# Explicit TensorE issue order for the closing products of the blocked output projections (`step_on` and `out_products`)

A Trainium2 kernel in Tile, reviewed for correctness before it was run.

## The reference

~~~python
import jax, jax.numpy as jnp
from jax import lax
import numpy as np
D_MODEL = 1024
BATCH = 1
SEQ = 1024
DEPTH = 2
N_HEADS_A = 8
HEAD_DIM_A = 64
KV_LATENT = 256
IDX_HEADS = 8
IDX_DIM = 64
TOPK_MAX = 256
Q_BLOCK = 128
SSM_D_INNER = 1024
SSM_HEADS = 16
SSM_HEAD_DIM = SSM_D_INNER // SSM_HEADS
SSM_GROUPS = 2
SSM_STATE = 128
SSM_CONV = 4
SSM_CHUNK = 128
SC_WIDTH = D_MODEL
SC_CONV = 3
D_FF = -(-8 * D_MODEL // (3 * 256)) * 256
EPS = 1e-6
A_SIZES = (N_HEADS_A * HEAD_DIM_A, KV_LATENT, IDX_HEADS * IDX_DIM, IDX_DIM, IDX_HEADS)
B_SIZES = (SSM_D_INNER, SSM_D_INNER + 2 * SSM_GROUPS * SSM_STATE, SSM_HEADS)
D_IN_EVEN = sum(A_SIZES) + sum(B_SIZES)
D_OUT_EVEN = N_HEADS_A * HEAD_DIM_A + SSM_D_INNER
kernel_name = "hybrid_dsa_ssd_shortconv_trunk"
def _rmsnorm(x, w):
    xf = x.astype(jnp.float32)
    y = xf * lax.rsqrt(jnp.mean(xf * xf, axis=-1, keepdims=True) + EPS)
    return y.astype(x.dtype) * w
def _split(h, sizes):
    cuts = [int(c) for c in np.cumsum(sizes)[:-1]]
    return jnp.split(h, cuts, axis=-1)
def _causal_dwconv(x, w):
    K = w.shape[0]
    return lax.conv_general_dilated(
        x, w[:, None, :], window_strides=(1,), padding=[(K - 1, 0)],
        dimension_numbers=("NWC", "WIO", "NWC"), feature_group_count=x.shape[-1])
def _dsa_attention(q, ckv, iq, ik, iw, w_uk, w_uv):
    b, S, _ = q.shape
    topk = min(TOPK_MAX, S // 4)
    nb = S // Q_BLOCK
    qb = jnp.moveaxis(q.reshape(b, nb, Q_BLOCK, N_HEADS_A, HEAD_DIM_A), 1, 0)
    iqb = jnp.moveaxis(iq.reshape(b, nb, Q_BLOCK, IDX_HEADS, IDX_DIM), 1, 0)
    iwb = jnp.moveaxis(iw.reshape(b, nb, Q_BLOCK, IDX_HEADS), 1, 0) * (IDX_HEADS ** -0.5)
    t0s = jnp.arange(nb, dtype=jnp.int32) * Q_BLOCK
    s_pos = jnp.arange(S, dtype=jnp.int32)
    def block(args):
        q_blk, iq_blk, iw_blk, t0 = args
        t_pos = t0 + jnp.arange(Q_BLOCK, dtype=jnp.int32)
        causal = s_pos[None, :] <= t_pos[:, None]
        il = jnp.einsum('bthd,bsd->bths', iq_blk, ik) * (IDX_DIM ** -0.5)
        score = jnp.einsum('bths,bth->bts', jax.nn.relu(il), iw_blk)
        score = jnp.where(causal[None], score, -jnp.inf)
        _, sel = lax.top_k(score, topk)
        c_sel = jax.vmap(lambda c, i: c[i])(ckv, sel)
        q_lat = jnp.einsum('bthd,hdc->bthc', q_blk, w_uk)
        logits = jnp.einsum('bthc,btkc->bthk', q_lat, c_sel).astype(jnp.float32) * (HEAD_DIM_A ** -0.5)
        valid = sel <= t_pos[None, :, None]
        logits = jnp.where(valid[:, :, None, :], logits, -jnp.inf)
        p = jax.nn.softmax(logits, axis=-1).astype(c_sel.dtype)
        o_lat = jnp.einsum('bthk,btkc->bthc', p, c_sel)
        o = jnp.einsum('bthc,hcd->bthd', o_lat, w_uv)
        return o.reshape(b, Q_BLOCK, N_HEADS_A * HEAD_DIM_A)
    out = lax.map(block, (qb, iqb, iwb, t0s))
    return jnp.moveaxis(out, 0, 1).reshape(b, S, N_HEADS_A * HEAD_DIM_A)
def _ssd_chunked(xs, dt, A, Bm, Cm):
    b, S, h, p = xs.shape
    g, n = Bm.shape[2], Bm.shape[3]
    r = h // g
    L = SSM_CHUNK
    c = S // L
    a = (dt * A).reshape(b, c, L, g, r)
    xdt = (xs * dt[..., None]).reshape(b, c, L, g, r, p)
    Bc = Bm.reshape(b, c, L, g, n)
    Cc = Cm.reshape(b, c, L, g, n)
    a_cs = jnp.cumsum(a, axis=2)
    tri = jnp.tril(jnp.ones((L, L), dtype=bool))
    seg = a_cs[:, :, :, None] - a_cs[:, :, None, :]
    decay = jnp.exp(jnp.where(tri[:, :, None, None], seg, -jnp.inf))
    cb = jnp.einsum('bclgn,bcsgn->bclsg', Cc, Bc)
    y_diag = jnp.einsum('bclsgr,bcsgrp->bclgrp', cb[..., None] * decay, xdt)
    decay_end = jnp.exp(a_cs[:, :, -1:] - a_cs)
    states = jnp.einsum('bclgn,bclgr,bclgrp->bcgrpn', Bc, decay_end, xdt)
    chunk_decay = jnp.exp(a_cs[:, :, -1])
    def step(hs, inp):
        dec, st = inp
        return hs * dec[..., None, None] + st, hs
    _, prev = lax.scan(step, jnp.zeros_like(states[:, 0]),
                       (jnp.moveaxis(chunk_decay, 1, 0), jnp.moveaxis(states, 1, 0)))
    prev = jnp.moveaxis(prev, 0, 1)
    y_off = jnp.einsum('bclgn,bcgrpn,bclgr->bclgrp', Cc, prev, jnp.exp(a_cs))
    return (y_diag + y_off).reshape(b, S, h, p)
def _mamba2(z, xbc, dt, conv_w, conv_b, dt_bias, A_log, D, norm_w):
    b, S, _ = z.shape
    xbc = jax.nn.silu(_causal_dwconv(xbc, conv_w) + conv_b)
    xs, Bm, Cm = _split(xbc, (SSM_D_INNER, SSM_GROUPS * SSM_STATE, SSM_GROUPS * SSM_STATE))
    xs = xs.reshape(b, S, SSM_HEADS, SSM_HEAD_DIM)
    Bm = Bm.reshape(b, S, SSM_GROUPS, SSM_STATE)
    Cm = Cm.reshape(b, S, SSM_GROUPS, SSM_STATE)
    dt = jax.nn.softplus(dt + dt_bias)
    A = -jnp.exp(A_log)
    y = _ssd_chunked(xs, dt, A, Bm, Cm) + xs * D[:, None]
    y = y.reshape(b, S, SSM_D_INNER) * jax.nn.silu(z)
    y = _rmsnorm(y.reshape(b, S, SSM_GROUPS, SSM_D_INNER // SSM_GROUPS),
                 norm_w.reshape(SSM_GROUPS, SSM_D_INNER // SSM_GROUPS))
    return y.reshape(b, S, SSM_D_INNER)
def _parallel_mixer_layer(x, attn_norm, in_w, kv_norm, w_uk, w_uv, conv_w, conv_b,
                          dt_bias, A_log, D, ssm_norm, out_w):
    h = _rmsnorm(x, attn_norm) @ in_w
    q, ckv, iq, ik, iw, z, xbc, dt = _split(h, A_SIZES + B_SIZES)
    y_a = _dsa_attention(q, _rmsnorm(ckv, kv_norm), iq, ik, iw, w_uk, w_uv)
    y_b = _mamba2(z, xbc, dt, conv_w, conv_b, dt_bias, A_log, D, ssm_norm)
    return x + jnp.concatenate([y_a, y_b], axis=-1) @ out_w
def _short_conv_layer(x, norm_w, in_w, conv_w, out_w):
    h = _rmsnorm(x, norm_w) @ in_w
    gate_b, gate_c, v = _split(h, (SC_WIDTH, SC_WIDTH, SC_WIDTH))
    y = gate_b * _causal_dwconv(gate_c * v, conv_w)
    return x + y @ out_w
def _swiglu_ffn(x, norm_w, w_gate, w_up, w_down):
    h = _rmsnorm(x, norm_w)
    return x + (jax.nn.silu(h @ w_gate) * (h @ w_up)) @ w_down
def setup_inputs(seed: int = 0) -> dict:
    key = jax.random.key(seed)
    ks = jax.random.split(key, 32)
    def nrm(k, shape, fan_in):
        return jax.random.normal(k, shape, jnp.float32) * (fan_in ** -0.5)
    def gain(k, n):
        return 1.0 + 0.02 * jax.random.normal(k, (n,), jnp.float32)
    dt0 = jnp.exp(jax.random.uniform(ks[10], (SSM_HEADS,), jnp.float32, np.log(1e-3), np.log(1e-1)))
    return {
        "x": jax.random.normal(ks[0], (BATCH, SEQ, D_MODEL), jnp.float32),
        "l0_attn_norm": gain(ks[1], D_MODEL),
        "l0_in_w": nrm(ks[2], (D_MODEL, D_IN_EVEN), D_MODEL),
        "l0_kv_norm": gain(ks[3], KV_LATENT),
        "l0_w_uk": nrm(ks[4], (N_HEADS_A, HEAD_DIM_A, KV_LATENT), KV_LATENT),
        "l0_w_uv": nrm(ks[5], (N_HEADS_A, KV_LATENT, HEAD_DIM_A), KV_LATENT),
        "l0_conv_w": nrm(ks[6], (SSM_CONV, SSM_D_INNER + 2 * SSM_GROUPS * SSM_STATE), SSM_CONV),
        "l0_conv_b": 0.02 * jax.random.normal(ks[7], (SSM_D_INNER + 2 * SSM_GROUPS * SSM_STATE,), jnp.float32),
        "l0_dt_bias": dt0 + jnp.log(-jnp.expm1(-dt0)),
        "l0_A_log": jnp.log(jax.random.uniform(ks[8], (SSM_HEADS,), jnp.float32, 1.0, 16.0)),
        "l0_D": 1.0 + 0.1 * jax.random.normal(ks[9], (SSM_HEADS,), jnp.float32),
        "l0_ssm_norm": gain(ks[11], SSM_D_INNER),
        "l0_out_w": nrm(ks[12], (D_OUT_EVEN, D_MODEL), D_OUT_EVEN),
        "l0_ffn_norm": gain(ks[13], D_MODEL),
        "l0_w_gate": nrm(ks[14], (D_MODEL, D_FF), D_MODEL),
        "l0_w_up": nrm(ks[15], (D_MODEL, D_FF), D_MODEL),
        "l0_w_down": nrm(ks[16], (D_FF, D_MODEL), D_FF),
        "l1_conv_norm": gain(ks[17], D_MODEL),
        "l1_in_w": nrm(ks[18], (D_MODEL, 3 * SC_WIDTH), D_MODEL),
        "l1_conv_w": nrm(ks[19], (SC_CONV, SC_WIDTH), SC_CONV),
        "l1_out_w": nrm(ks[20], (SC_WIDTH, D_MODEL), SC_WIDTH),
        "l1_ffn_norm": gain(ks[21], D_MODEL),
        "l1_w_gate": nrm(ks[22], (D_MODEL, D_FF), D_MODEL),
        "l1_w_up": nrm(ks[23], (D_MODEL, D_FF), D_MODEL),
        "l1_w_down": nrm(ks[24], (D_FF, D_MODEL), D_FF),
        "final_norm": gain(ks[25], D_MODEL),
    }
def reference(x, l0_attn_norm, l0_in_w, l0_kv_norm, l0_w_uk, l0_w_uv, l0_conv_w, l0_conv_b,
              l0_dt_bias, l0_A_log, l0_D, l0_ssm_norm, l0_out_w, l0_ffn_norm, l0_w_gate,
              l0_w_up, l0_w_down, l1_conv_norm, l1_in_w, l1_conv_w, l1_out_w, l1_ffn_norm,
              l1_w_gate, l1_w_up, l1_w_down, final_norm):
    layers = (
        ((l0_attn_norm, l0_in_w, l0_kv_norm, l0_w_uk, l0_w_uv, l0_conv_w, l0_conv_b,
          l0_dt_bias, l0_A_log, l0_D, l0_ssm_norm, l0_out_w),
         (l0_ffn_norm, l0_w_gate, l0_w_up, l0_w_down)),
        ((l1_conv_norm, l1_in_w, l1_conv_w, l1_out_w),
         (l1_ffn_norm, l1_w_gate, l1_w_up, l1_w_down)),
    )
    for i in range(DEPTH):
        mix_p, ffn_p = layers[i]
        if i % 2 == 0:
            x = _parallel_mixer_layer(x, *mix_p)
        else:
            x = _short_conv_layer(x, *mix_p)
        x = _swiglu_ffn(x, *ffn_p)
    return _rmsnorm(x, final_norm)
_drawn_inputs = setup_inputs
def setup_inputs(seed=0):
    import zlib
    import numpy as np
    out = dict(_drawn_inputs(seed))
    spreads = {}
    factors = {'l0_kv_norm': 8.0,
     'l0_ssm_norm': 2.979,
     'l0_ffn_norm': 3.36,
     'l1_conv_norm': 2.775,
     'l1_ffn_norm': 5.833,
     'final_norm': 2.805}
    for name, (base, spread) in spreads.items():
        noise = np.random.default_rng([zlib.crc32(name.encode()), seed]).standard_normal(out[name].shape)
        drawn = base * np.exp(spread * noise) if base else spread * noise
        out[name] = __import__('jax').numpy.asarray(drawn.astype(out[name].dtype))
    for name, factor in factors.items():
        out[name] = (out[name] * factor).astype(out[name].dtype)
    return out
~~~

## The kernel before

This version passed the check below.

Parts that the change does not touch are left out, as marked.

~~~python
from contextlib import ExitStack, nullcontext
import concourse.bass as bass
import concourse.tile as tile
from concourse import mybir
from concourse.masks import make_identity
from concourse._compat import with_exitstack
F32 = mybir.dt.float32
F32R = mybir.dt.float32r
BF16 = mybir.dt.bfloat16
I32 = mybir.dt.int32
AF = mybir.ActivationFunctionType
ALU = mybir.AluOpType
PSUM = bass.MemoryType.PSUM
DRAM = bass.MemoryType.DRAM
P = 128
T = 1024
D = 1024
KT = D // P
HF = 512
FF = 2816
NF = FF // P
EPS = 1e-6
NH = 8
HD = 64
CKV = 256
TOPK = 256
NB = T // P
BIG = 3.0e38
NEG = -1.0e30
def f32(ap):
    return ap.bitcast(F32)
class WStream:
    def __init__(self, nc, pool, ahead):
        self.nc, self.pool, self.ahead = nc, pool, ahead
        self.specs, self.made, self.pos = [], [], 0
    def add(self, key, pieces, nk, ncol):
        self.specs.append((key, pieces, nk, ncol))
    def _emit(self, i):
        nc = self.nc
        key, pieces, nk, ncol = self.specs[i]
        raw = self.pool.tile([P, nk, ncol], F32, name=f"wr{i}", tag="wr", bufs=2)
        for off, ap in pieces:
            n = ap.shape[1]
            nc.sync.dma_start(raw[:, :, off:off + n], ap.rearrange("(k p) m -> p k m", p=P))
        hi = self.pool.tile([P, nk, ncol], F32R, name=f"wh{i}", tag="w", bufs=8)
        lo = self.pool.tile([P, nk, ncol], F32R, name=f"wl{i}", tag="w", bufs=8)
# ... lines 47 to 60 left out
class Steps:
# ... lines 62 to 65 left out
    def note(self, fn):
        self.fns.append((fn, None, False))
    def get(self):
        while len(self.made) < self.pos + self.ahead + 1 and self.nxt < len(self.fns):
            fn, test, real = self.fns[self.nxt]
            if test is not None and not test():
                break
            self.nxt += 1
# ... lines 74 to 80 left out
class Trunk:
    def __init__(self, ctx, tc, a, out):
        self.ctx, self.tc, self.nc, self.a, self.out = ctx, tc, tc.nc, a, out
        self.n = 0
        self.cp = ctx.enter_context(tc.tile_pool(name="const", bufs=1))
        self.wp = ctx.enter_context(tc.tile_pool(name="wpool", bufs=1))
        self.sp = ctx.enter_context(tc.tile_pool(name="spool", bufs=1))
        self.pp = ctx.enter_context(tc.tile_pool(name="psum", bufs=1, space=PSUM))
        self.dp = ctx.enter_context(tc.tile_pool(name="dram", bufs=1, space=DRAM))
# ... lines 90 to 102 left out
    def s(self, dt=F32, shape=(P, HF), nm="s"):
        return self.sp.tile(list(shape), dt, name=self.uid(nm), tag="s", bufs=32)
    def x_(self, dt=F32, nm="x"):
        return self.sp.tile([P, HF], dt, name=self.uid(nm), tag="x", bufs=4)
    def t(self, dt=F32, shape=(P, HF), nm="t", tag="t"):
        return self.tp.tile(list(shape), dt, name=self.uid(nm), tag=tag, bufs=self.TAGS[tag])
    def scope(self, **tags):
        if self.tstack is not None:
            self.tstack.close()
        self.tstack = self.ctx.enter_context(ExitStack())
        self.TAGS = tags
        self.tp = self.tstack.enter_context(self.tc.tile_pool(name=self.uid("tpool"), bufs=1))
    def c(self, shape, dt=F32, nm="c"):
        n = self.uid(nm)
        return self.cp.tile(list(shape), dt, name=n, tag=n)
    def sm(self, shape, dt=F32, nm="sm", bufs=3):
        return self.cp.tile(list(shape), dt, name=self.uid(nm), tag=nm, bufs=bufs)
    def ps(self, nm="ps"):
        return self.pp.tile([P, HF], F32, name=self.uid(nm), tag="ps", bufs=4)
    def mm(self, nm="mm"):
        return self.pp.tile([P, HF], F32, name=self.uid(nm), tag="mm", bufs=4)
    TKRATE = 3.0
    ORDER = mybir.DependencyInfo(mybir.DependencyClass.NoSync, mybir.DependencyReason.DATA)
    LNEXP = "natural_log_exp_and_others"
    def mm3(self, out, terms):
        n = len(terms)
        for i, ((ah, al), (bh, bl)) in enumerate(terms):
            self.nc.tensor.matmul(out, ah, bh, start=i == 0, stop=False)
            self.nc.tensor.matmul(out, ah, bl, start=False, stop=False)
            self.nc.tensor.matmul(out, al, bh, start=False, stop=i == n - 1)
    def tr(self, out, in_, start):
        k = in_.shape[0]
        self.nc.tensor.matmul(out, in_, self.ident[:k, :k], is_transpose=True, start=True, stop=True)
    def split(self, hi, lo, src, eng=None):
        self.nc.scalar.copy(hi, src)
# ... lines 138 to 182 left out
    def plan(self):
        a, w = self.a, self.w
        W = a["l0_in_w"]
# ... lines 186 to 198 left out
        O = a["l0_out_w"]
# ... lines 200 to 205 left out
    HO = (1, 0)
    XO = [8, 10, 0, 1, 2, 3, 9, 11, 4, 5, 6, 7]
# ... lines 208 to 212 left out
    def first_norm(self):
# ... lines 214 to 217 left out
        SQ = (8, 6)
# ... lines 219 to 240 left out
        for hf in range(2):
# ... lines 242 to 245 left out
            for dh in range(2):
                for tb, row in enumerate(xt[hf * 4:hf * 4 + 4]):
                    nc.vector.tensor_scalar(row[dh], row[dh], rs[:, tb:tb + 1], None, op0=ALU.mult)
            for k in range(KT):
# ... lines 250 to 258 left out
    def misc(self, h):
        nc = self.nc
        W = self.w.get("misc")
# ... lines 262 to 283 left out
    def stack(self, ps):
        nc = self.nc
        E, O, L = self.t(F32R, nm="stE"), self.t(F32R, nm="stO"), self.t(F32R, nm="stL")
# ... lines 287 to 293 left out
    OFF = [sum((i + 1) * P for i in range(b)) for b in range(NB + 1)]
    def scores(self, h):
        nc = self.nc
        sts = []
        for step in range(5):
            if step < 4:
                W = self.w.get(("iq", step))
# ... lines 301 to 304 left out
            for tb in range(NB):
                for e in range(2):
                    q = st[tb // 4][e][:, (tb % 4) * P:(tb % 4 + 1) * P]
                    n = (tb + 1) * P
                    for sc in range((n + HF - 1) // HF):
                        w = min(HF, n - sc * HF)
                        ps = (self.ps, self.mm)[(tb + e + sc) % 2]()
                        kH, kL = self.kd[sc]
                        nc.tensor.matmul(ps[:, :w], q, kH[:, :w], start=True, stop=False)
                        nc.tensor.matmul(ps[:, :w], q, kL[:, :w], start=False, stop=True)
                        r = self.t(nm="relu")
                        nc.scalar.activation(r[:, :w], ps[:, :w], AF.Relu, scale=0.125)
                        o = self.sc[:, self.OFF[tb] + sc * HF:self.OFF[tb] + sc * HF + w]
                        iw = self.iw[:, tb, 2 * j + e:2 * j + e + 1]
                        if j == 0 and e == 0:
                            nc.vector.tensor_scalar(o, r[:, :w], iw, None, op0=ALU.mult)
                        else:
# ... lines 322 to 331 left out
    def mslot(self, b):
        key = self.mkey(b)
        if key not in self.mtile:
            self.mtile[key] = self.t(BF16, (P, T), nm="mask", tag="mk")
        n = (b + 1) * P
        return self.mtile[key][:, :n] if b == key else self.mtile[key][:, T - n:]
    def topk(self):
# ... lines 339 to 356 left out
        while True:
            more = [next(g, 0) for g in (act, dve)]
            if not any(more):
                break
            yield 1
        for bs, (cnt, kk, sgn, m) in zip(sets, st):
# ... lines 363 to 365 left out
            for i, b in enumerate(bs):
                n = (b + 1) * P
                X = self.blk(b)
# ... lines 369 to 384 left out
        for key, tl in self.mtile.items():
            self.d_mask[key] = self.dp.tile([P, T], BF16, name=f"d_mask{key}")
            w = (key + 1) * P if key in (7, 3) else T
            nc.sync.dma_start(self.d_mask[key][:, :w], tl[:, :w])
    ACTB = (7, 5)
    DVEB = (6, 4, 3, 2)
    def search_dve(self, bs, cnt, kk, sgn, m):
        nc = self.nc
        n = len(bs)
        for bit in range(30, -1, -1):
            cand = self.sm([P, n], I32, nm="cand", bufs=2)
            nc.vector.tensor_scalar(cand, m, 1 << bit, None, op0=ALU.bitwise_or)
            cf = f32(cand)
            for i, b in enumerate(bs):
                self.count(self.blk(b), cf[:, i:i + 1], ALU.is_ge, cnt[:, i:i + 1])
            take = self.sm([P, n], I32, nm="take", bufs=2)
# ... lines 401 to 403 left out
    def search_act(self, bs, cnt, kk, sgn, m):
        nc = self.nc
        nb = len(bs)
        tot = self.c([P, nb])
        for i, b in enumerate(bs):
            nc.vector.tensor_scalar(tot[:, i:i + 1], kk[:, i:i + 1], 2.0, -float((b + 1) * P),
                                    op0=ALU.mult, op1=ALU.add)
# ... lines 411 to 416 left out
        def search(m2, n):
            nc.vector.memset(m2, 0.0)
            for bit in range(n, 0, -1):
                neg = self.sm([P, nb], nm="neg", bufs=2)
                nc.vector.tensor_scalar(neg, m2, -1.0, -float(1 << bit), op0=ALU.mult, op1=ALU.add)
                sg = self.sm([P, nb], nm="sg_", bufs=2)
                for i, b in enumerate(bs):
                    junk = self.junk[0] if i else self.junk[1]
                    nc.scalar.activation(junk[:, :(b + 1) * P], d[i], AF.Sign, bias=neg[:, i:i + 1],
# ... lines 426 to 429 left out
                yield 1
        for i, b in enumerate(bs):
            bits(i, b, ALU.arith_shift_right, 16)
            nc.vector.tensor_scalar(d[i], d[i].bitcast(I32), 2.0, 1.0, op0=ALU.mult, op1=ALU.add)
        yield from search(hi, 15)
        up = self.c([P, nb])
        nc.vector.tensor_scalar(up, hi, 1.0, None, op0=ALU.add)
        for i, b in enumerate(bs):
            w = (b + 1) * P
            tmp = self.t(shape=(P, T), nm="pre", tag="pre")[:, :w]
# ... lines 440 to 456 left out
    def topk_init(self, bs):
# ... lines 458 to 460 left out
        n255 = self.c([P, nb])
        for i, b in enumerate(bs):
            nc.gpsimd.iota(n255[:, i:i + 1], pattern=[[0, 1]], base=b * P + 1 - 255, channel_multiplier=1,
                           allow_small_or_imprecise_dtypes=True)
# ... lines 465 to 471 left out
        nc.vector.tensor_tensor(kk, d, n255, op=ALU.add)
        for i, b in enumerate(bs):
            nc.vector.tensor_scalar(self.blk(b), self.blk(b), sgn[:, i:i + 1], None, op0=ALU.mult)
            self.causal_fill(b, -BIG)
# ... lines 476 to 478 left out
    def dt_stage(self):
        nc = self.nc
        S = [P, P]
# ... lines 482 to 503 left out
        pa = self.ps()
        nc.tensor.matmul(pa[:, :P], self.tri, av, start=True, stop=True)
        self.acs = self.c([P, NB, 16])
        acs = self.acs.rearrange("p c h -> p (c h)")
        nc.vector.tensor_copy(acs, pa[:, :P])
        pt = self.ps()
        nc.tensor.matmul(pt[:, :P], self.ones, av, start=True, stop=True)
        self.de = self.c([P, NB, 16])
        de = self.de.rearrange("p c h -> p (c h)")
# ... lines 513 to 521 left out
        self.d_acs = self.dp.tile([P, P], F32, name="d_acs")
        self.d_eacs = self.dp.tile([P, P], F32, name="d_eacs")
        nc.sync.dma_start(self.d_acs, at)
        nc.sync.dma_start(self.d_eacs, et)
    def inproj_rest(self, h, side):
        nc = self.nc
        self.d_x = self.dp.tile([1536, T], F32, name="d_x")
        self.d_z = self.dp.tile([1024, T], F32, name="d_z")
        self.d_q = [self.dp.tile([512, T], F32, name=f"d_q{i}") for i in range(2)]
        for j in self.XO:
            W = self.w.get(("xbc", j))
# ... lines 533 to 539 left out
        for j in range(4):
            W = self.w.get(("q", j))
# ... lines 542 to 548 left out
        self.d_ck = self.dp.tile([CKV, T], F32, name="d_ck")
        for j in range(2):
            W = self.w.get(("ckv", j))
# ... lines 552 to 559 left out
    def z_gen(self, h):
        nc = self.nc
        for j in range(8):
            W = self.w.get(("z", j))
# ... lines 564 to 569 left out
    def conv(self, acc, src, w, K, tail):
        nc = self.nc
        for s in range(1, K):
            wk = w[:, K - 1 - s]
            nc.vector.scalar_tensor_tensor(acc[:, s:], src[:, :HF - s], wk, acc[:, s:], op0=ALU.mult, op1=ALU.add)
            if tail is not None:
                nc.vector.scalar_tensor_tensor(acc[:, :s], tail[:, K - 1 - s:], wk, acc[:, :s],
                                               op0=ALU.mult, op1=ALU.add)
    def after(self, inst, prev):
        if prev is not None:
            self.tc.add_manual_dep(inst.ins, prev.ins.name, self.ORDER, reason="order")
        return inst
    def xbc_conv(self, g, hf):
# ... lines 583 to 586 left out
        for j in (8 + g, 10 + g, 4 * g, 4 * g + 1, 4 * g + 2, 4 * g + 3):
            lead = 3 if hf else 0
            r = raws[:, j - 4 * g] if hf == 0 and j < 8 else self.t(shape=(P, 3 + HF), nm="xraw", tag="r")
            nc.sync.dma_start(r[:, :lead + HF], self.d_x[j * P:(j + 1) * P, hf * HF - lead:(hf + 1) * HF])
            acc = self.t(nm="xbc", tag="xb")
# ... lines 592 to 599 left out
    def silus(self, conv, gate):
# ... lines 601 to 610 left out
        for t in tiles:
            self.aprev = self.after(nc.scalar.activation(t, t, AF.Silu), self.aprev)
        self.aprev = self.after(nc.scalar.preload_act_table_set(self.LNEXP), self.aprev)
    PR = {'ob1': 80, 'pv': 300, 'oa': 300, 'gate': 10, 'lg': -40, 'sa': 40}
    def pr(self, key):
# ... lines 616 to 625 left out
    def step(gen, n):
        for _ in range(n):
            if gen is None or next(gen, 0) == 0:
                return
    def ssd(self, z):
        self.xbc, self.yb = {}, [[None, None] for _ in range(KT)]
        self.aprev = None
        prev = [None, None]
        seg = [(hf, g) for hf in range(2) for g in range(2)]
        cv = [self.hp(self.xbc_conv(g, hf), 'cv') for hf, g in seg]
# ... lines 636 to 639 left out
        gate = ob = None
        for n, (i, hf, g, c4) in enumerate(units):
            if c4 == 0:
                yr = self.t(shape=(P, 4, HF), nm="yr", tag="yr")
# ... lines 644 to 653 left out
            with self.pr("sb"):
                self.ssd_b(prev, yr, *st)
            st = nx
            self.step(gate, 4)
# ... lines 658 to 666 left out
            if n == 9:
                ob = self.hp(self.outproj_b(0), 'ob0')
            elif ob is not None:
                self.step(ob, 2)
        self.step(gate, 99)
        self.step(ob, 99)
    GP = ((0,0),)
    GJ = (0,2)
    def gate(self, hf, g, yr, z):
# ... lines 676 to 684 left out
        pn = self.ps()
        nc.tensor.matmul(pn, self.ones, acc, start=True, stop=True)
        nc.scalar.activation(acc, pn, AF.Ln, bias=self.eps, scale=1.0 / 512)
        nc.scalar.activation(acc, acc, AF.Exp, scale=-0.5)
        yield 1
        for j in range(4):
            k = g * 4 + j
            hi, lo = self.s(F32R, nm="ybh"), self.s(F32R, nm="ybl")
            wv = self.vt["ssm"][:, k:k + 1]
            if (hf, g) in self.GP and j in self.GJ:
                nc.vector.scalar_tensor_tensor(yr[:, j], yr[:, j], wv, acc, op0=ALU.mult, op1=ALU.mult)
                self.split(hi, lo, yr[:, j], nc.gpsimd)
# ... lines 697 to 712 left out
    def ssd_a(self, g, c, xbc):
        nc, v4, v8 = self.nc, self.v4, self.v8
        cs = slice((c % 4) * P, (c % 4 + 1) * P)
        mm = nc.tensor.matmul
        B, C = xbc[8 + g], xbc[10 + g]
        xs = [xbc[4 * g + j][:, cs] for j in range(4)]
# ... lines 719 to 723 left out
        M = []
        for q in range(2):
            L = self.t(nm="L", tag="L")
# ... lines 727 to 731 left out
            e = nc.scalar.activation(L, L, AF.Exp, scale=-1.0)
            self.after(e, self.aprev)
            self.aprev = e
            nc.vector.tensor_tensor(v4(L), v4(L), cbm.unsqueeze(1).to_broadcast([P, 4, P]), op=ALU.mult)
# ... lines 736 to 749 left out
        if c > 0:
            EB = self.t(nm="EB", tag="EB")
# ... lines 752 to 756 left out
    def ssd_b(self, states, yr, g, c, C, M, xd, bt, xw, EB):
        nc, v4, v8 = self.nc, self.v4, self.v8
        cs = slice((c % 4) * P, (c % 4 + 1) * P)
        mm = nc.tensor.matmul
        prev = states[g]
        if c > 0:
            po = self.ps()
            for j in range(4):
                js = slice(j * P, (j + 1) * P)
                mm(po[:, js], prev[:, js], C[:, cs], start=True, stop=True)
        py = self.ps()
        for h in range(8):
            mm(py[64 * (h % 2):64 * (h % 2) + 64, (h // 2) * P:(h // 2 + 1) * P], xd[:, h * HD:(h + 1) * HD],
               M[h // 4][:, (h % 4) * P:(h % 4 + 1) * P], start=True, stop=True)
        if c < NB - 1:
            pst = self.ps()
            mm(pst, bt, xw, start=True, stop=True)
            new = self.t(nm="st", tag="st")
            if prev is None:
                nc.scalar.copy(new, pst)
            else:
                nc.vector.tensor_tensor(v8(new), v8(prev), self.b8(self.cd, g, c), op=ALU.mult)
                nc.vector.tensor_tensor(new, pst, new, op=ALU.add)
            states[g] = new
# ... lines 781 to 786 left out
    def outproj_b(self, hf):
        nc = self.nc
        x = self.a["x"].rearrange("o t d -> (o t) d")
        for j in range(8):
# ... lines 791 to 795 left out
            for tb in range(4):
                nc.tensor.matmul(ps[:, tb * P:(tb + 1) * P], xt[:, tb * P:(tb + 1) * P], self.ident,
                                 is_transpose=True, start=tb == 0, stop=False)
            for k in range(KT):
                yh, yl = self.yb[k][hf]
                nc.tensor.matmul(ps, Wh[:, k], yh, start=False, stop=False)
                nc.tensor.matmul(ps, Wh[:, k], yl, start=False, stop=False)
                nc.tensor.matmul(ps, Wl[:, k], yh, start=False, stop=k == KT - 1)
            o = self.x_(nm="x1")
            (nc.scalar.copy, nc.vector.tensor_copy)[j % 2](o, ps)
# ... lines 806 to 809 left out
    def kv_stage(self):
# ... lines 811 to 847 left out
        self.d_k = [self.dp.tile([512, T], F32, name=f"d_k{i}") for i in range(2)]
        for j in range(4):
            js = slice(j * P, (j + 1) * P)
            for hf in range(2):
                ps = self.ps()
                self.mm3(ps, [((wk[k][0][:, js], wk[k][1][:, js]), cn[k][hf]) for k in range(2)])
                hi, lo = self.t(F32R, nm="kh"), self.t(F32R, nm="kl")
                self.split(hi, lo, ps)
                for t, d in ((hi, self.d_k[0]), (lo, self.d_k[1])):
                    nc.sync.dma_start(d[js, hf * HF:(hf + 1) * HF], f32(t))
            yield 1
        self.v = []
# ... lines 860 to 880 left out
    def rsbcast(self, sq, scale, last):
        nc = self.nc
        ps = self.ps()
        nc.tensor.matmul(ps, self.ones, sq, start=True, stop=True)
        self.rsqrt(sq, ps, scale, last)
        return sq
    def rsqrt(self, out, ps, scale, last):
        nc = self.nc
        ld = self.after(nc.scalar.preload_act_table_set(self.LNEXP), last)
        self.after(nc.scalar.activation(out, ps, AF.Ln, bias=self.eps, scale=scale), ld)
        nc.scalar.activation(out, out, AF.Exp, scale=-0.5)
    def scale_split(self, x, rb, wv, alloc, eng=None):
# ... lines 893 to 898 left out
    def attention(self):
        self.ya = [[None] * 4, [None] * 4]
        self.raw = {}
        self.d_rs = self.dp.tile([NH, NB, P], F32, name="d_rs")
        pend, cur = [], None
        for G in self.HO:
            for h in range(NH):
# ... lines 906 to 910 left out
                while lg or cur:
                    if lg and next(lg, 0) == 0:
                        lg = None
                    if cur and next(cur, 0) == 0:
                        cur = None
                    yield 1
# ... lines 917 to 936 left out
    def logits(self, G, hd, pts):
        nc = self.nc
        q, kH, kL, sums = hd
        for ti in range(4):
# ... lines 941 to 945 left out
            for sc in range(nch):
                w = min(HF, n - sc * HF)
                ps = self.mm()
                lq = q[:, ti * P:(ti + 1) * P]
                nc.tensor.matmul(ps[:, :w], lq, kH[sc][:, :w], start=True, stop=False)
                nc.tensor.matmul(ps[:, :w], lq, kL[sc][:, :w], start=False, stop=True)
                lm = self.s(nm="lm")
                nc.vector.tensor_tensor_reduce(
# ... lines 954 to 957 left out
            nc.vector.tensor_scalar(nm, mx[:, nch - 1:nch], -0.125, None, op0=ALU.mult)
            for sc, (lm, w) in enumerate(row):
                nc.scalar.activation(lm[:, :w], lm[:, :w], AF.Exp, bias=nm, scale=0.125,
                                     accum_out=sums[:, ti, sc:sc + 1])
            pts.append(row)
            yield 1
    def pv(self, h, G, pts, hd):
# ... lines 965 to 983 left out
        for sb in range(nsb):
# ... lines 985 to 993 left out
            last = sb == nsb - 1
            nc.tensor.matmul(po[:, c0:], v, ph[:, c0:], start=sb == 0, stop=False)
            nc.tensor.matmul(po[:, c0:], v, pl[:, c0:], start=False, stop=last)
            if sb % (G + 1) == G:
                yield 1
# ... lines 999 to 1006 left out
    def outproj_a(self, hf):
        nc = self.nc
        for j in range(KT):
# ... lines 1010 to 1012 left out
            if j % 2 == 0:
                Wh, Wl = self.w.get(("oa", hf, j // 2))
            js = slice((j % 2) * P, (j % 2 + 1) * P)
            ps = self.mm()
            self.mm3(ps, [((Wh[:, k, js], Wl[:, k, js]), self.ya[hf][k]) for k in range(4)])
            self.resid(j, hf, ps)
            yield 1
    EARLY = 6
    def outproj_a4(self, hf):
        nc = self.nc
        W, ps = [], []
        def part(j, ks):
            (Wh, Wl), p = W[j], ps[j]
            for k in ks:
                yh, yl = self.ya[hf][k]
                nc.tensor.matmul(p, Wh[:, k], yh, start=k == 0, stop=False)
                nc.tensor.matmul(p, Wh[:, k], yl, start=False, stop=False)
                nc.tensor.matmul(p, Wl[:, k], yh, start=False, stop=k == 3)
        for j in range(KT):
            st = self.s(nm="x")
            nc.sync.dma_start(st, self.d_x1[j * P:(j + 1) * P, hf * HF:(hf + 1) * HF])
            self.x[j][hf] = st
            if j % 2 == 0:
                Wh, Wl = self.w.get(("oa", hf, j // 2))
            js = slice((j % 2) * P, (j % 2 + 1) * P)
            W.append((Wh[:, :, js], Wl[:, :, js]))
            ps.append(self.mm() if j < 4 or j >= self.EARLY else self.ps())
            if j < self.EARLY:
# ... lines 1041 to 1063 left out
    def wsplit(self, src, shape=None):
        w = self.wp.tile([P, 2, HF], F32R, name=self.uid("wc"), tag="w", bufs=8)
        hi, lo = w[:, 0], w[:, 1]
        h, l = (x if shape is None else x.rearrange("p (k m) -> p k m", k=shape) for x in (hi, lo))
        self.split(h, l, src)
        return hi, lo
    EARLY_U = 6
    def unit_steps(self, src, prods, parts):
        nc = self.nc
        st = {}
        def begin():
            st["r"] = []
            for i in range(2):
                r = self.wp.tile([P, 4, 256], F32, name=self.uid("wr"), tag="wr", bufs=2)
                self.wload = nc.sync.dma_start(r, src[i * HF:(i + 1) * HF].rearrange("(k p) m -> p k m", p=P))
                st["r"].append(r)
        def step(i):
            if "r" not in st:
                begin()
            r0, r1 = st["r"]
# ... lines 1084 to 1106 left out
    UNIT = (1, 6, 7, 5, 2, 4, 3)
    def plan_in(self, srcs, parts):
        for src in srcs[:self.EARLY_U]:
            self.early_steps(src)
        for n, src in enumerate(srcs):
            self.unit_steps(src, [i for i in self.UNIT if n >= self.EARLY_U or i not in (1, 2)],
                            parts if n == 0 else {})
    def prod(self, H, i):
        ps = self.mm() if i % 2 else self.ps()
        wh, wl = self.st.get()
        n = len(H[i])
        for k, (h, l) in enumerate(H[i]):
            ks = slice(k * P, (k + 1) * P)
            self.nc.tensor.matmul(ps, wh[:, ks], h, start=k == 0, stop=False)
            self.nc.tensor.matmul(ps, wh[:, ks], l, start=False, stop=False)
            self.nc.tensor.matmul(ps, wl[:, ks], h, start=False, stop=k == n - 1)
        return ps
    def first_product(self, H):
# ... lines 1125 to 1139 left out
    def unit(self, H, cons, p1=None):
        first = p1 is None
        if first:
            p1 = self.first_product(H)
# ... lines 1144 to 1165 left out
    def left(self, x11, x12, x21, x22):
# ... lines 1167 to 1172 left out
        return {1: x11, 2: x12, 3: s4, 4: x22, 5: s1, 6: s2, 7: x21}
    def keep(self, ops, d, k, nk, eng=None):
        for i, t in ops.items():
            r = ((i - 1) * nk + k) * P
            (eng or self.nc.sync).dma_start(d[r:r + P], t)
    def wsums(self, dn, k, nk, d, side):
        nc = self.nc
        v = nc.gpsimd
        x = []
        for i in range(2):
            for c in range(2):
                t = self.x_(nm="wd")
                ld = nc.sync.dma_start(t, dn[(2 * k + i) * P:(2 * k + i + 1) * P, c * HF:(c + 1) * HF])
                self.after(ld, self.wload)
                x.append(t)
        if side == "L":
            a11, a21, a12, a22 = x
            self.add(a22, a21, a22)
            self.sub(a21, a11, a21)
            self.sub(a11, a22, a11)
            self.sub(a12, a12, a11)
            ops = {5: a22, 7: a21, 6: a11, 3: a12}
        else:
            b11, b12, b21, b22 = x
            self.sub(b22, b22, b12)
            self.sub(b12, b12, b11)
            self.add(b11, b22, b11)
            self.sub(b21, b21, b11)
            ops = {7: b22, 5: b12, 6: b11, 4: b21}
        self.keep(ops, d, k, nk, v)
    def wblock(self, dn, d, nk, side, i, k, n):
        at = {"L": {1: (0, 0), 2: (1, 0), 4: (1, 1)}, "R": {1: (0, 0), 2: (1, 0), 3: (1, 1)}}[side].get(i)
        if at is None:
            return self.kblock(d, nk, i, k, n)
        v = dn.rearrange("(k i p) m -> i p k m", i=2, p=P)
        return v[at[0], :, k:k + n, at[1] * HF:(at[1] + 1) * HF]
    def kblock(self, d, nk, i, k, n):
        r = ((i - 1) * nk + k) * P
        return d[r:r + n * P].rearrange("(k p) m -> p k m", p=P)
    def plan_out(self, nk, order, L, R, ready):
        nc = self.nc
        st = {}
        def step(i, k):
            if k % 2 == 0:
                n = min(2, nk - k)
                st["l"] = self.wp.tile([P, 2, HF], F32, name=self.uid("lr"), tag="wr", bufs=2)
                nc.gpsimd.dma_start(st["l"][:, :n], L(i, k, n))
            r = self.t(nm="rr")
            nc.sync.dma_start(r.rearrange("p (k m) -> p k m", k=1), R(i, k, 1))
            W = self.wsplit(st["l"][:, k % 2])
            hi, lo = self.t(F32R, nm="rh"), self.t(F32R, nm="rl")
            self.split(hi, lo, r)
            return W, (hi, lo)
        for i in order:
            for k in range(nk):
                self.st.add(lambda i=i, k=k: step(i, k), lambda k=k: ready() > min(k + (k % 2 == 0), nk - 1))
    LAST = 3
    def step_on(self, ps, p, op, start, stop):
        (wh, wl), (h, l) = op
        js = slice(p * P, (p + 1) * P)
        self.nc.tensor.matmul(ps, wh[:, js], h, start=start, stop=False)
        self.nc.tensor.matmul(ps, wh[:, js], l, start=False, stop=False)
        self.nc.tensor.matmul(ps, wl[:, js], h, start=False, stop=stop)
    def out_products(self, nk, order, load, done):
        nc = self.nc
        U = {}
        X = {}
        for n, i in enumerate(order):
            for ab in {4: ((1, 0),), 2: ((0, 0),), 5: ((1, 1), (0, 1))}.get(i, ()):
                X[ab] = [load(ab, p) for p in range(4)]
            ps = [(self.ps, self.mm)[n % 2]() for _ in range(4)]
            pre = {4: (((1, 0), "u3"),), 2: (((0, 0), "p1"),), 5: (((1, 1), "u3"), ((0, 1), "u2"))}.get(i, ())
            ops = []
            for k in range(nk):
                ops.append(self.st.get())
                if k == nk // 2:
                    for ab, u in pre:
                        for p in range(4):
                            self.add(X[ab][p], X[ab][p], U[u][p])
                if i != 3 or k < nk - self.LAST:
                    for p in range(4):
                        self.step_on(ps[p], p, ops[k], k == 0, k == nk - 1)
            for p in range(4):
                if i == 3:
                    for k in range(nk - self.LAST, nk):
                        self.step_on(ps[p], p, ops[k], k == 0, k == nk - 1)
                if i == 1:
                    t = self.s(nm="p1")
                    nc.scalar.copy(t, ps[p])
                    U.setdefault("p1", []).append(t)
                elif i == 6:
                    t = self.s(nm="u2")
                    self.add(t, ps[p], U["p1"][p])
                    U.setdefault("u2", []).append(t)
                elif i == 7:
                    t = self.s(nm="u3")
                    self.add(t, ps[p], U["u2"][p])
                    U.setdefault("u3", []).append(t)
                else:
                    for ab in {4: ((1, 0),), 2: ((0, 0),), 5: ((1, 1), (0, 1)), 3: ((0, 1),)}[i]:
                        x = X[ab][p]
                        self.add(x, ps[p], x)
                        if not (i == 5 and ab == (0, 1)):
                            done(ab, p, x)
    def square(self, hf, x, first):
        s = self.s(nm="sq")
        self.last[hf] = self.nc.scalar.activation(s, x, AF.Square)
        if first:
            self.ssq[hf] = s
        else:
            self.add(self.ssq[hf], self.ssq[hf], s)
    def spill(self, d, hf):
        for j in range(KT):
            self.nc.gpsimd.dma_start(d[j * P:(j + 1) * P, hf * HF:(hf + 1) * HF], self.x[j][hf])
    def hsplit(self, src, alloc):
        hi, lo = alloc(F32R, nm="hh"), alloc(F32R, nm="hl")
        self.split(hi, lo, src)
        return hi, lo
    def norm_first(self, key, H):
        hf = self.HO[0]
        rb = self.rsbcast(self.ssq[hf], 1.0 / D, self.last[hf])
        for k in range(KT):
            x = self.x[k][hf]
            self.nc.vector.scalar_tensor_tensor(x, x, self.vt[key][:, k:k + 1], rb, op0=ALU.mult, op1=ALU.mult)
            H.setdefault(1 + k // 4, []).append(self.hsplit(x, self.t))
    def norm_second(self, key, H, mid=None):
        nc = self.nc
        h0, h1 = self.HO
        x = self.x
        self.rb = rb = self.rsbcast(self.ssq[h1], 1.0 / D, self.last[h1])
        if mid is not None:
            mid()
        self.t2 = []
        for k in range(4):
            for j in (k, 4 + k):
                b = x[j][h1]
                nc.vector.scalar_tensor_tensor(b, b, self.vt[key][:, j:j + 1], rb, op0=ALU.mult, op1=ALU.mult)
            self.sub(x[k][h1], x[k][h1], x[k][h0])
            t = self.s(nm="t2")
            self.sub(t, x[4 + k][h1], x[k][h1])
            self.t2.append(t)
            H.setdefault(6, []).append(self.hsplit(t, self.t))
    def norm_parts(self, H):
        h0, h1 = self.HO
        def part(i, js, hf, minus):
            def f():
                H[i] = []
                for k, j in enumerate(js):
                    b = self.x[j][hf]
                    if minus is not None:
                        self.sub(b, *minus(k, b))
                    hi, lo = self.t(F32R, nm="hh"), self.s(F32R, nm="hl")
# ... lines 1325 to 1330 left out
    def plan_ffn(self, ly, side, H):
        a = self.a
        NP = NF // 2
# ... lines 1334 to 1336 left out
        d_g = self.dp.tile([7 * NP * P, HF], F32, name=f"d_g{ly}")
        d_w = self.dp.tile([7 * NP * P, HF], F32, name=f"d_w{ly}")
# ... lines 1339 to 1347 left out
    SEVEN = {"R": (1, 6, 7, 4, 2, 5, 3), "L": (1, 6, 7, 4, 5, 2, 3)}
    def ffn_in(self, st, H, second):
        nc = self.nc
        NP = st["NP"]
        S = [{} for _ in range(NP)]
# ... lines 1353 to 1364 left out
        for p in range(NP):
# ... lines 1366 to 1369 left out
            if st["side"] == "R":
                ops = self.right(s[0, 0], s[0, 1], s[1, 0], s[1, 1])
            else:
                ops = self.left(s[0, 0], s[1, 0], s[0, 1], s[1, 1])
            self.keep(ops, st["d_g"], p, NP)
            S[p] = None
            st["n"] += 1
    def xload(self, d):
# ... lines 1378 to 1383 left out
        return load
    def out_to_x(self, nk, d_x, d_new, key, H):
        n = [0, 0]
        def done(ab, p, x):
# ... lines 1388 to 1391 left out
            if n[b] == KT:
                if d_new is not None:
                    self.spill(d_new, hf)
                elif b == 0:
                    self.turn(hf)
                if b == 0:
                    self.norm_first(key, H)
        self.out_products(nk, self.SEVEN["R"], self.xload(d_x), done)
    def turn(self, hf):
        nc = self.nc
# ... lines 1402 to 1410 left out
    def out_final(self, st):
# ... lines 1412 to 1425 left out
        def done(ab, p, x):
            a, b = ab
            if (a, p) not in got:
                got[a, p] = (self.c([P, 2], nm="fss"), {})
            ss, xs = got[a, p]
# ... lines 1431 to 1444 left out
    def plan_conv(self, H):
# ... lines 1446 to 1450 left out
        d_y = self.dp.tile([7 * 4 * P, HF], F32, name="d_y")
        d_w = self.dp.tile([7 * 4 * P, HF], F32, name="d_wo")
# ... lines 1453 to 1457 left out
    CVB = [("cvcvbbcvbcvb"[n], q) for n, q in enumerate((0, 0, 1, 1, 0, 1, 2, 2, 2, 3, 3, 3))]
    def conv_in(self, st, H, second):
        nc = self.nc
        S = [({}, {}) for _ in range(4)]
# ... lines 1462 to 1465 left out
        def cv(q):
            def cons(i, j, t):
# ... lines 1468 to 1473 left out
                hf = self.HO[j]
                if (i, 0) in acc and (i, 1) in acc:
                    for h in self.HO:
                        self.conv(acc[i, at[h]], u[i, at[h]], w, 3, u[i, at[0]][:, HF - 2:] if h else None)
            return cons
        def cb(q):
            held = []
            def cons(i, j, t):
                held.append((i, j, t))
                acc = S[q][1]
                while len(acc) == 4 and held:
                    i, j, t = held.pop()
                    nc.vector.tensor_tensor(acc[i, j], t, acc[i, j], op=ALU.mult)
            return cons
        cons = [{"c": cc, "v": cv, "b": cb}[w](q) for w, q in self.CVB]
        p1 = self.early(H, cons[:self.EARLY_U], second)
        for n, (w, q) in enumerate(self.CVB):
            self.unit(H, cons[n], p1[n] if n < len(p1) else None)
            if w == "b":
# ... lines 1493 to 1497 left out
    def run(self):
# ... lines 1499 to 1510 left out
        def side(k):
            acc[0] += k * self.TKRATE
            while left[0] and acc[0] >= 1.0:
                acc[0] -= 1.0
                if next(tk, 0) == 0:
                    left[0] = False
            return left[0]
        self.inproj_rest(h, side)
        self.scope(xb=12, L=4, xd=2, xw=2, EB=2, y=2, st=3, yr=2, r=3, g=4)
        self.d_x1 = self.dp.tile([D, T], F32, name="d_x1")
# ... lines 1521 to 1523 left out
        kv, ob = self.hp(self.kv_stage(), 'kv'), self.hp(self.outproj_b(1), 'ob1')
        for i, _ in enumerate(kv):
            if i < 4:
                next(ob, 0)
        self.x = [[None, None] for _ in range(KT)]
        at = self.attention()
        oa = None
        for i, _ in enumerate(at):
            if i % 4 == 0:
                next(ob, 0)
            if oa is None and self.ya[self.HO[0]][3] is not None:
                oa = self.hp(self.outproj_a(self.HO[0]), 'oa')
            if oa is not None:
                next(oa, 0)
        for _ in oa:
# ... lines 1539 to 1541 left out
        H = [{} for _ in range(3)]
        f0, cv, f1 = self.plan_ffn("l0", "R", H[0]), self.plan_conv(H[1]), self.plan_ffn("l1", "L", H[2])
        d = [self.dp.tile([D, T], F32, name=f"d_r{i}") for i in range(2)]
        self.d_xT = self.dp.tile([T, D], F32, name="d_xT")
# ... lines 1546 to 1559 left out
_INS = ["x", "l0_attn_norm", "l0_in_w", "l0_kv_norm", "l0_w_uk", "l0_w_uv", "l0_conv_w", "l0_conv_b",
# ... lines 1561 to 1563 left out
_OUTS = [((1, 1024, 1024), "float32")]
def kernel(**inputs):
# ... lines 1566 to 1569 left out
    from concourse.bass_utils import run_bass_kernel_spmd as _run
    nc = _bacc.Bacc("TRN2", target_bir_lowering=False, num_devices=1)
    arrays, args = {}, {}
    for name in _INS:
        v = _np.ascontiguousarray(inputs[name])
        arrays[f"in_{name}_dram"] = v
        args[name] = nc.dram_tensor(f"in_{name}_dram", v.shape, _mybir.dt.from_np(v.dtype), kind="ExternalInput").ap()
    shape, dtype = _OUTS[0]
    out = nc.dram_tensor("out_0_dram", shape, _mybir.dt.from_np(_np.dtype(dtype)), kind="ExternalOutput").ap()
# ... lines 1579 to 1583 left out
~~~

## The change

In the last block product of each output projection (`i == 3`), the final `LAST` contraction steps are written column block by column block, so that each PSUM bank finishes early and its add, square and store overlap the remaining matmuls. The scheduler was free to interleave these matmuls differently. The change makes `step_on` return its last matmul and take an optional predecessor. It then links the closing matmuls of the four blocks into one chain of no-semaphore ordering edges, starting from the last matmul of the preceding steps.

~~~diff
--- before.py
+++ after.py
@@ -1226,14 +1226,16 @@
         for i in order:
             for k in range(nk):
                 self.st.add(lambda i=i, k=k: step(i, k), lambda k=k: ready() > min(k + (k % 2 == 0), nk - 1))
     LAST = 3
-    def step_on(self, ps, p, op, start, stop):
+    def step_on(self, ps, p, op, start, stop, prev=None):
         (wh, wl), (h, l) = op
         js = slice(p * P, (p + 1) * P)
-        self.nc.tensor.matmul(ps, wh[:, js], h, start=start, stop=False)
-        self.nc.tensor.matmul(ps, wh[:, js], l, start=False, stop=False)
-        self.nc.tensor.matmul(ps, wl[:, js], h, start=False, stop=stop)
+        for n, (w, x) in enumerate(((wh, h), (wh, l), (wl, h))):
+            m = self.nc.tensor.matmul(ps, w[:, js], x, start=start and n == 0, stop=stop and n == 2)
+            if prev is not None:
+                prev = self.after(m, prev)
+        return m
     def out_products(self, nk, order, load, done):
         nc = self.nc
         U = {}
         X = {}
@@ -1244,19 +1246,21 @@
             pre = {4: (((1, 0), "u3"),), 2: (((0, 0), "p1"),), 5: (((1, 1), "u3"), ((0, 1), "u2"))}.get(i, ())
             ops = []
             for k in range(nk):
                 ops.append(self.st.get())
+                if i == 3 and k == nk - 1:
+                    end = m
                 if k == nk // 2:
                     for ab, u in pre:
                         for p in range(4):
                             self.add(X[ab][p], X[ab][p], U[u][p])
                 if i != 3 or k < nk - self.LAST:
                     for p in range(4):
-                        self.step_on(ps[p], p, ops[k], k == 0, k == nk - 1)
+                        m = self.step_on(ps[p], p, ops[k], k == 0, k == nk - 1)
             for p in range(4):
                 if i == 3:
                     for k in range(nk - self.LAST, nk):
-                        self.step_on(ps[p], p, ops[k], k == 0, k == nk - 1)
+                        end = self.step_on(ps[p], p, ops[k], k == 0, k == nk - 1, end)
                 if i == 1:
                     t = self.s(nm="p1")
                     nc.scalar.copy(t, ps[p])
                     U.setdefault("p1", []).append(t)
~~~

## The check

The check is the build for the chip, then a run in the instruction-level simulator with its race detector on. The run must end, and the outputs must be finite and agree with the reference within bounds. The ways it can end:

A. it passes
B. a data race: two accesses to the same memory (SBUF, PSUM or DRAM) that nothing orders, a PSUM bank conflict among them
C. a semaphore race: a wait that different increments can meet, or an increment or clear that is not ordered with a wait and can change what the wait sees
D. deadlock or hang: instructions wait on each other for ever, whether the build finds the cycle, the simulator stops, or the run times out
E. NaN or inf turns up in an output or on the way
F. wrong values: finite, but they differ from the reference by more than the check allows
G. a read of memory that was never written or still holds another tile's data, or an access out of bounds
H. the build refuses the kernel: no space, an operand or instruction that the hardware rules do not allow, or a check of the builder such as low-precision accumulation
I. the chip stops the program with an error

## The review, before the run

**Arithmetic of the new loop.** The three matmuls become a loop over `((wh, h), (wh, l), (wl, h))`, which are the same pairs in the same order. `start=start and n == 0` sets the flag only on the first matmul, and `stop=stop and n == 2` only on the last, as before. In the chained part `k` starts at `nk - 3`. With `nk` = 11 for the FFNs (`NF // 2`) and 4 for the convolution layer, that is 8 or 1. No chained matmul carries `start`, so no PSUM written-bits are cleared in mid-group. Each bank accumulates in the same order, so the values do not change.

**Definition of `end` and `m`.** `end = m` runs at `i == 3`, `k == nk - 1`. Steps `k < nk - LAST` have already run in this same product: k = 0..7 for `nk` = 11 and k = 0 for `nk` = 4. So `m` is the third matmul of block `p` = 3 at k = 7 or 0. Both names are bound before use. The `n` and `x` inside `step_on` are local and do not touch the caller's `n` or `x`.

**Direction of the edges.** `after(inst, prev)` calls `add_manual_dep(inst.ins, prev.ins.name, ...)`, the form already used for activation ordering. Each edge goes from a later-written matmul to the one written just before it in the chain. There are 4 × 3 × 3 = 36 edges per output projection, and all follow program order. Edges alone cannot close a cycle.

**PSUM.** Product 3 sits at index 6 of either order, so its four banks come from tag `ps` (bufs=4). Earlier users of that tag include product 2 or 5 and the reduction in `norm_first`, all written earlier. Each result is read by `self.add(x, ps[p], x)`, which still depends on that bank's last matmul by data. The chain adds no semaphore and should remove none. Successive links inside one block already have a write-after-write dependency on one engine. The Trainium skill's page "PSUM — Partial Sum Buffer" says matmuls start and complete in program order, so an ordering edge is enough there.

**Slots, the least trusted place.** A cycle needs a chained matmul waiting for an operand whose slot is freed only by a later chained matmul. Block 0 now needs `ops[nk-3]`, `ops[nk-2]` and `ops[nk-1]` live together. Before, the scheduler could have run step nk-3 for all four blocks first and released it.
- Tag `w`: one tile per step, bufs=8, three held. The tile eight back belongs to a step consumed before the chain. Steps prefetched for the next phase are first written after these, so they cannot take these slots.
- Tag `wr`: bufs=2. `lr` tiles are released by the split operations, not by matmuls, and those splits need only older `w` slots.
- Tag `t`: each step makes `rr`, `rh` and `rl`, so three steps need at most 9. `norm_first` may already hold 16 tiles (8 rows, hi and lo), giving 25. The count for this scope is in lines not shown. The next norm stage keeps 16 + 8 + 4 × 4 = 40 such tiles if its products coexist, which suggests a size near 40. SBUF room, after 64 KiB for `s`, 32 KiB for `w` and small pools, allows about that many 2 KiB tiles.
- Tags `s` and `x`: allocation order is unchanged, and no chained matmul's operands come from them.

**DRAM and other engines.** No DMA, DRAM tile or DVE/ACT/Pool instruction is altered. Reads of `d_g` and `d_w` remain gated in the trace by `ready()` and ordered by the tile dependencies. A different PE order can change which waits are generated.

**Build.** `matmul` must return a handle with `.ins`, as the activation and DMA calls do. No visible line used a matmul's return value before, so this rests on the common builder interface. No shape, dtype or operand changes. The unused `prev=None` path makes no edge.

**Numerics and memory.** Nothing new is read, and every `ops[k]` is written by its split before the matmul.

Chances: A 92%, B 1.5%, C 0.5%, D 3%, E 0.3%, F 0.7%, G 0.5%, H 1.2%, I 0.3%.

Forecast: A

## The result

The version passed the check. It also gave the right result on a Trainium2 chip.

## Why

**The arithmetic is the same.** The new loop in `step_on` walks `((wh, h), (wh, l), (wl, h))`, the order of the three removed calls. `start=start and n == 0` keeps the clearing flag on one matmul per group. If `n == 0` were missing, all three matmuls of step k = 0 would clear the written-bits, and the first two products would be overwritten. The chained steps begin at `nk - self.LAST`, which is 8 for `nk` = 11 and 1 for `nk` = 4, so `k == 0` is false there and nothing in the chain clears a bank's written-bits.

**The chain has a defined head.** `end = m` runs when `i == 3 and k == nk - 1`. By then the steps `k < nk - self.LAST` of the same product have run, so `m` is the last matmul of block 3 at k = 7 or k = 0. With `nk` = 3 those steps would be empty and `m` would come from the product before. That would still be an older matmul, but not the intended head.

**The edges all point backwards.** `prev = self.after(m, prev)` names an earlier-written instruction as predecessor, and `end` carries the result into the next call. There are 4 × 3 × 3 = 36 such edges per pass, and they only forbid orders that differ from the code's. Starting block 0 from a matmul that itself depends on block 0, such as a later link of the chain, would close a cycle.

**Reads of PSUM keep their own ordering.** `ORDER` is a NoSync edge, so it guards no data. The reader `self.add(x, ps[p], x)` depends on the bank by its tile. The edges link only TensorE instructions, so no cross-engine wait rests on them.

**Operand slots were the real risk.** The old code was already written block by block, but the scheduler could run step `nk - 3` for all four blocks and free its operands. The chain takes that freedom away. In code order, the splits that write the operands of step `nk - 1` stand before every chained matmul. The last reader of step `nk - 3` is the chained matmul of block 3.

If a tag had too few slots, the split for step `nk - 1` would wait for a slot that only block 3's reads free, while block 0's last step, which must precede block 3, would wait for that split. Tag `w` has 8 slots at one tile per step, so three steps fit. Tag `wr` has 2, but its tiles are read by the splits and not by matmuls, and those splits need `w` slots that steps before the chain free. Tag `t` needs up to 9 tiles for three steps, next to 16 that `norm_first` can hold in `out_to_x`.

A slot deadlock is found at the build, and the build went through. That settles that the slots suffice, without giving the margin in tag `t`.

**What is not settled.** No run shows the instruction order before and after, nor a time, so whether the edges changed the schedule is open. No run with a larger `LAST` or a smaller pool is shown, so the failures described here are reasoning, not run.

## On a chip

The simulator pass leaves open whether TensorE on the chip keeps the order that these semaphore-free edges assume. The Trainium skill's page "TensorE: Matmul & The Clock Gate" states that matmuls stay in program order and only weight loads are pulled ahead, and the reported chip run gave the right result. Nothing shown says whether the kernel became faster there.

## The review in hindsight

The forecast was right. The step that decided it was to separate the two things the change could affect. The matmul sequence and its flags were shown to be unchanged. The 36 edges were shown to follow program order, so the main remaining way to fail was slot pressure in the closing product, next to the unverified point that `matmul` returns a handle with `.ins`, which the build accepted.

The review stated that risk exactly ("Block 0 now needs `ops[nk-3]`, `ops[nk-2]` and `ops[nk-1]` live together") and counted it per tag. `bufs=8` closes tag `w` by a printed line.

The count for tag `t` was weaker. "which suggests a size near 40" is an inference from what a later stage seems to hold at once, not a count read from code. It proved harmless, since the build found no cycle, but the run does not confirm the number.

## What to carry to other kernels

When a change adds ordering edges without semaphores, check first that each edge follows code order, and then which reorderings it forbids. A forbidden reordering can keep operands alive longer, so count the tiles that must now be live together against `bufs` for each tag. Confirm that the data dependencies between engines still come from the tiles, because such an edge guards no data. When repeated matmul calls are folded into a loop, check that `start` is true on the same matmuls as before and on none in the middle of a group.
